# A change to a kernel

A Trainium2 kernel in Tile. Each change is traced through the code before it is run; then its result is given, and at the end why.

## The inputs

From the reference program:

~~~python
D_MODEL = 1024
BATCH = 1
SEQ = 1024
DEPTH = 2
HEAD_DIM = 64
EPS = 1e-6
NEG_INF = -1e30
A_HEADS = 8
A_BRANCHES = ((128, 1), (512, 4), (2048, 16))
T5_BUCKETS = 32
T5_MAX_DIST = 1024
B_HEADS = 8
B_Q_RANK = 768
B_KV_RANK = 256
B_NOPE = 64
B_ROPE = 32
B_V = 64
ROPE_BASE = 10000.0
ATTN_BLOCK = 128
C_GROUPS = 8
C_GROUP_W = 64
C_CHUNK = 128
C_WIDTH = C_GROUPS * C_GROUP_W
D_HEADS = 8
GRID_W = 64
NA_ROWS = 8
NA_COLS = 16
FFN_HIDDEN = -(-8 * D_MODEL // (3 * 256)) * 256
A_WIDTH = A_HEADS * HEAD_DIM
D_WIDTH = D_HEADS * HEAD_DIM
EVEN_IN = 3 * A_WIDTH + B_Q_RANK + B_KV_RANK + B_ROPE
EVEN_MIX = A_WIDTH + B_HEADS * B_V
ODD_IN = 2 * C_WIDTH + 3 * D_WIDTH
ODD_MIX = C_WIDTH + D_WIDTH
N_EVEN = (DEPTH + 1) // 2
N_ODD = DEPTH // 2
kernel_name = 'hybrid_dilated_mla_gmlp_natten_encoder'
_drawn_inputs = setup_inputs
def setup_inputs(seed: int = 0) -> dict:
    key = jax.random.key(seed)
    ks = jax.random.split(key, 20)
    def nrm(k, shape, scale):
        return jax.random.normal(k, shape, jnp.float32) * scale
    def gain(k, shape):
        return 1.0 + 0.05 * jax.random.normal(k, shape, jnp.float32)
    return {
        'x': nrm(ks[0], (BATCH, SEQ, D_MODEL), 1.0),
        't5_bias': nrm(ks[1], (T5_BUCKETS, A_HEADS), 0.2),
        'norm_mix': gain(ks[2], (DEPTH, D_MODEL)),
        'norm_ffn': gain(ks[3], (DEPTH, D_MODEL)),
        'ev_w_in': nrm(ks[4], (N_EVEN, D_MODEL, EVEN_IN), D_MODEL ** -0.5),
        'ev_q_gain': gain(ks[5], (N_EVEN, B_Q_RANK)),
        'ev_kv_gain': gain(ks[6], (N_EVEN, B_KV_RANK)),
        'ev_w_uq': nrm(ks[7], (N_EVEN, B_Q_RANK, B_HEADS * (B_NOPE + B_ROPE)), B_Q_RANK ** -0.5),
        'ev_w_ukv': nrm(ks[8], (N_EVEN, B_KV_RANK, B_HEADS * (B_NOPE + B_V)), B_KV_RANK ** -0.5),
        'ev_w_out': nrm(ks[9], (N_EVEN, EVEN_MIX, D_MODEL), EVEN_MIX ** -0.5),
        'od_w_in': nrm(ks[10], (N_ODD, D_MODEL, ODD_IN), D_MODEL ** -0.5),
        'od_v_gain': gain(ks[11], (N_ODD, C_WIDTH)),
        'od_w_s': nrm(ks[12], (N_ODD, C_GROUPS, C_CHUNK, C_CHUNK), C_CHUNK ** -0.5),
        'od_b_s': nrm(ks[13], (N_ODD, C_GROUPS, C_CHUNK), 0.1),
        'od_rpb': nrm(ks[14], (N_ODD, D_HEADS, 2 * NA_ROWS - 1, 2 * NA_COLS - 1), 0.2),
        'od_w_out': nrm(ks[15], (N_ODD, ODD_MIX, D_MODEL), ODD_MIX ** -0.5),
        'ffn_w_gu': nrm(ks[16], (DEPTH, D_MODEL, 2 * FFN_HIDDEN), D_MODEL ** -0.5),
        'ffn_w_down': nrm(ks[17], (DEPTH, FFN_HIDDEN, D_MODEL), FFN_HIDDEN ** -0.5),
        'final_gain': gain(ks[18], (D_MODEL,)),
    }
def setup_inputs(seed=0):
    import zlib
    import numpy as np
    out = dict(_drawn_inputs(seed))
    spreads = {}
    factors = {'ev_q_gain': 8.0,
     'ev_kv_gain': 8.0,
     'od_v_gain': 42.95,
     'od_rpb': 46.394,
     't5_bias': 8.0,
     'norm_ffn': 5.379,
     'od_b_s': 21.325}
    for name, (base, spread) in spreads.items():
        noise = np.random.default_rng([zlib.crc32(name.encode()), seed]).standard_normal(out[name].shape)
        drawn = base * np.exp(spread * noise) if base else spread * noise
        out[name] = __import__('jax').numpy.asarray(drawn.astype(out[name].dtype))
    for name, factor in factors.items():
        out[name] = (out[name] * factor).astype(out[name].dtype)
    return out
~~~

## The kernel

This version passes the check below. Parts that the changes do not touch are left out, as marked.

~~~python
import numpy as np
from contextlib import ExitStack
import concourse.bass as bass
import concourse.tile as tile
from concourse import mybir
F32 = mybir.dt.float32
F32R = mybir.dt.float32r
AF = mybir.ActivationFunctionType
ALU = mybir.AluOpType
AX = mybir.AxisListType
PSUM = bass.MemoryType.PSUM
P = 128
S = 1024
D = 1024
KC = 8
HID = 2816
EPS = 1e-6
BIG = 1e30
SHARE = {("a1", 2): ("T1h", 0), ("b1", 2): ("T1h", 1024), ("a1", 3): ("T1l", 0), ("b1", 3): ("T1l", 1024),
         ("a1", 4): ("T3l", 0), ("b1", 4): ("T3l", 512), ("b3", 0): ("T3l", 1024), ("a2", 0): ("T3h", 0),
         ("b2", 0): ("T3h", 1024), ("a2", 1): ("T0h", 0), ("b2", 1): ("T0h", 1024), ("b3", 1): ("T0l", 0),
# ... lines 22 to 32 stand in the diff
        self.tc, self.nc, self.I, self.out = tc, tc.nc, I, out
        self.dbg = dbg or {}
        self.uid = 0
        self.wdone = 0
        self.ahead = False
# ... lines 38 to 40 left out
    def t(self, pool, shape, dt, tag, bufs=None):
        return pool.tile(shape, dt, tag=tag, name=self.name(tag), bufs=bufs)
    def dma(self, eng, dst, src):
        dst = dst if dst.dtype == F32 else dst.bitcast(F32)
        src = src if src.dtype == F32 else src.bitcast(F32)
        eng.dma_start(dst, src)
    def split(self, hi, lo, src, scale=None, eng=None):
        nc = self.nc
        if scale is None:
            nc.scalar.activation(hi, src, AF.Copy)
            (eng or nc.vector).tensor_tensor(lo, src, hi.bitcast(F32), ALU.subtract)
        else:
            nc.scalar.activation(hi, src, AF.Copy, scale=scale)
            nc.vector.scalar_tensor_tensor(lo, src, scale, hi.bitcast(F32), ALU.mult, ALU.subtract)
    def mm3(self, ps, l, r, start, stop):
        mm = self.nc.tensor.matmul
        mm(ps, lhsT=l[0], rhs=r[0], start=start, stop=False)
        mm(ps, lhsT=l[0], rhs=r[1], start=False, stop=False)
        mm(ps, lhsT=l[1], rhs=r[0], start=False, stop=stop)
    def wload(self, ring, src, kcn, n):
        nc = self.nc
        raw = self.t(ring, [P, 2, 512], F32, "raw", bufs=self.raw_bufs)
# ... lines 63 to 69 left out
        else:
            nc.sync.dma_start(r, src)
        self.split(h, l, r)
        return h, l
    def rstd_from_ssq(self, pool, ssq, n, w=1):
# ... lines 75 to 92 stand in the diff
        return h
    def to_T(self, ps, h, hT, t, nk=KC):
        nc = self.nc
        pt = self.t(ps, [P, nk, P], F32, "b")
        for k in range(nk):
            nc.tensor.transpose(pt[:, k], h[:, k * P:(k + 1) * P], self.ident)
        sl = slice(t * P, (t + 1) * P)
        self.split(hT[0][:, :nk, sl], hT[1][:, :nk, sl], pt)
    def bcast_row(self, dst, src_row):
        n = src_row.shape[-1]
        self.nc.sync.dma_start(dst, bass.AP(src_row.tensor, src_row.offset, [[0, P], [1, n]]))
    def consts(self, ctx):
        tc, nc, I = self.tc, self.nc, self.I
        cp = self.cp = ctx.enter_context(tc.tile_pool(name="cp", bufs=1))
        self.ident = self.t(cp, [P, P], F32, "ident")
        self.bsel = self.t(cp, [96, 3, P], F32R, "bsel")
# ... lines 109 to 118 stand in the diff
        self.dma(nc.sync, self.ident, I["ident"])
        self.dma(nc.sync, self.bmask, I["c_bmask"])
        e = self.t(wk, [P, 8, 2, 64], F32R, "evv").bitcast(F32).rearrange("p a b c -> p (a b c)")
        o1, b0 = e[:, :P], e[:96, P:4 * P].rearrange("p (a b) -> p a b", a=3)
        nc.vector.memset(o1, 1.0)
# ... lines 124 to 126 left out
    def skew(self, src, dst, heads):
        for h in heads:
            row = src[h]
            self.dma(self.nc.sync, dst[h], bass.AP(row.tensor, row.offset, [[0, P], [1, 1024]]))
    def layer0_in(self, mixT):
        tc, nc, I = self.tc, self.nc, self.I
# ... lines 133 to 144 left out
        tt_ = nc.vector.tensor_tensor
        cP, ps = self.pool("l0ps", 4, space=PSUM)
        cF, pf = self.pool("l0f", side="right")
        rbc = self.t(pf, [P, S], F32, "rbc")
        self.open_slots()
        self.cHB, self.pHB = self.pool("atb", 2)
        craw = [self.t(self.pHB, [P, 2048], F32, "bPh", bufs=2) for i in range(2)]
        cB1 = self.open_B("right", self.pHB)
        self.open_T((("bV", "bX"), ("bQ", "bQ"), ("bK", "bK"), ("bPh", "bPh")), self.pHB)
# ... lines 154 to 160 stand in the diff
                x = self.t(wk, [P, D], F32, "xt") if n == 0 else rbc
            elif n % 2 == 0:
                xs.append(self.t(self.rA, [P, 2048], F32, "raw", bufs=2))
                x = xs[-1][:, :D]
            else:
                x = xs[-1][:, D:]
# ... lines 167 to 169 left out
        gain = self.t(wk, [P, D], F32, "gain")
        self.bcast_row(gain, I["norm_mix"][0])
# ... lines 172 to 175 left out
        def load_v(u):
# ... lines 177 to 179 left out
            for a in range(2):
                s = self.slot()
                self.split(s[0], s[1], raw[:, a * 1024:(a + 1) * 1024])
                for b in range(2):
                    ws.append([y[:, b * 512:(b + 1) * 512] for y in s])
        def load_c(u):
# ... lines 186 to 188 left out
            self.split(*w, raw)
        def proj(t, extra):
            sl = slice(t % 4 * P, (t % 4 + 1) * P)
            pb = self.t(ps, [P, 1024], F32, "b")
            for c0, n, w in ((0, 512, lambda k: ws[k]), (512, 288, lambda k: [y[:, k] for y in wc])):
                for k in range(8):
                    if t < 4:
                        l = [y[:, k, sl] for y in o["B1"]]
                    elif k < 4:
                        l = [y[:, k] for y in extra]
                    else:
                        l = [y[:, k - 4, sl] for y in o["B2"]]
                    self.mm3(pb[:, c0:c0 + n], l, w(k), k == 0, k == 7)
            rows = slice(t * P, (t + 1) * P)
            ev = self.t(wk, [P, 8, 2, 64], F32R, "evv")
            self.split(ev[:, :, 0], ev[:, :, 1], pb[:, :512].rearrange("p (h d) -> p h d", d=64))
            self.dma(nc.sync, self.vS[rows].rearrange("p h d -> p (h d)"), ev.rearrange("p h l d -> p (h l d)"))
# ... lines 206 to 218 stand in the diff
                load_v(1)
                load_c(0)
                load_c(1)
            if 0 < n < 7:
                nx = load_x(n + 1)
            if prev is not None:
                proj(*prev)
            prev = (t, extra)
        proj(*prev)
        self.close(cS)
        cW = self.open_wk(False)
        wk = self.wk
        sacc = self.t(wk, [P, S], F32, "sacc")
        first = [True, True]
        def emit_c(base):
            def f(i, j, c, later):
                nb = c.shape[-1] // 512
                for b in range(nb):
# ... lines 237 to 240 left out
                    if first[j]:
                        first[j] = False
                        nc.scalar.activation(d, s, AF.Square)
                    else:
                        sq = self.t(wk, [P, 512], F32, "sq", bufs=2)
                        nc.scalar.activation(sq, s, AF.Square)
                        nc.gpsimd.tensor_tensor(d, d, sq, ALU.add)
            return f
        def emit_qk(dst, scale):
            def f(i, j, c, later):
                ev = self.t(wk, [P, 2, 2, 512], F32R, "ev")
                self.split(ev[:, 0], ev[:, 1], c.rearrange("p (b n) -> p b n", b=2), scale)
# ... lines 253 to 271 left out
        def values(ts):
            e = self.t(wk, [P, 8, 288], F32R, "pc").rearrange("p a b -> p (a b)")
            for i, t in enumerate(ts):
# ... lines 275 to 278 left out
                self.split(e4[:, :, 0], e4[:, :, 1], pb[:, :512].rearrange("p (h d) -> p h d", d=64))
# ... lines 280 to 287 left out
        def cq(k, raw, w):
            g = gq[:, k:k + 1]
            nc.scalar.activation(w[0], raw, AF.Copy, scale=g)
            nc.vector.scalar_tensor_tensor(w[1], raw, g, w[0].bitcast(F32), ALU.mult, ALU.subtract)
            cqT.append(w)
# ... lines 293 to 303 left out
        def early2():
# ... lines 305 to 308 left out
            self.split(*st["wr"], raw)
# ... lines 310 to 325 left out
        cW, wk = self.pool("l0d")
# ... lines 327 to 329 left out
        def emit_T(pb, dst, j):
            ev = evt()
            self.split(ev[0], ev[1], pb)
# ... lines 333 to 338 left out
        for i in range(2):
            nc.gpsimd.tensor_tensor(rt[:, i], rt[:, i], rbc, ALU.mult)
# ... lines 341 to 345 left out
        self.split(*[x[:, :4] for x in wu], uq_raw("bQ", 512, 0, 512))
        st["r0"] = 512
        self.split(*[x[:, 4:] for x in wu], uq_raw("bV", 256, 0, 512))
        wh = [[x[:, a] for x in wu] for a in range(6)]
# ... lines 350 to 353 left out
        for x, (u, v, op) in enumerate(((0, 1, ALU.subtract), (1, 0, ALU.add))):
            tt_(a, p1, rt[:, u], ALU.mult)
            tt_(b, p2, rt[:, v], ALU.mult)
            tt_(a, a, b, op)
            ev = evt()
            self.split(ev[0], ev[1], a)
# ... lines 360 to 362 left out
        self.ps = ps
        for j in range(4):
            if j == 1:
                S_ = self.att_st[0]
# ... lines 367 to 373 left out
            tt_(a, pb, rbc, ALU.mult)
            emit_T(a, self.qbS, j)
        self.close(cU, cF, cW, cQ, cP)
    def t5_tables(self, ps_):
        tc, nc, I = self.tc, self.nc, self.I
# ... lines 379 to 386 left out
        ps = self.t(ps_, [P, 1024], F32, "b")
# ... lines 388 to 390 left out
        nc.vector.scalar_tensor_tensor(lc, ps[:8], -1.0, lc, ALU.mult, ALU.add)
        self.dma(nc.sync, self.r5, lc)
    def rpb_tables(self):
        tc, nc, I = self.tc, self.nc, self.I
# ... lines 395 to 399 left out
        nc.gpsimd.tensor_scalar(r, r, -1.0, None, ALU.mult)
        self.dma(nc.sync, self.rp, r)
    def kv_norm(self, wk):
        nc, I = self.nc, self.I
        tt_ = nc.vector.tensor_tensor
# ... lines 405 to 410 left out
        ssq = self.t(wk, [P, 8], F32, "ssq8")
        for t in range(8):
            junk = self.t(wk, [P, 512], F32, "sq", bufs=2)
            nc.scalar.activation(junk[:, :256], pc[:, t, :256], AF.Square, accum_out=ssq[:, t:t + 1])
        r = self.rstd_from_ssq(wk, ssq, 256, 8)
        for t in range(8):
            nc.vector.scalar_tensor_tensor(pc[:, t, :256], pc[:, t, :256], r[:, t:t + 1], gk, ALU.mult, ALU.mult)
# ... lines 418 to 420 left out
        tt_(kr[:, :, :16], x1, c, ALU.mult)
        tt_(tm[:, :, :16], x2, s, ALU.mult)
        tt_(kr[:, :, 16:], x1, s, ALU.mult)
        tt_(tm[:, :, 16:], x2, c, ALU.mult)
        tt_(kr[:, :, :16], kr[:, :, :16], tm[:, :, :16], ALU.subtract)
        tt_(kr[:, :, 16:], kr[:, :, 16:], tm[:, :, 16:], ALU.add)
        return pc, kr
    def kv_turn(self, wk, ps, ck, pc, kr):
        nc = self.nc
        for k in range(3):
            m = P if k < 2 else 32
            pt = self.t(ps, [P, S], F32, "b")
            for t in range(8):
                nc.tensor.transpose(pt[:m, t * P:(t + 1) * P], pc[:, t, k * P:(k + 1) * P] if k < 2 else kr[:, t], self.ident)
            if k < 2:
                self.split(ck[0][:, k], ck[1][:, k], pt)
            else:
                ev = self.t(wk, [P, 2, 1024], F32R, "ev")
                self.split(ev[:m, 0], ev[:m, 1], pt[:m])
                for i in range(2):
                    self.dma(nc.sync, self.kpS[i], ev[:m, i])
    def q_rstd(self, wk, ps, sacc):
        nc = self.nc
        one = self.ones.bitcast(F32)
        pb = self.t(ps, [P, S], F32, "b")
        for t in range(8):
            nc.tensor.matmul(pb[:, t:t + 1], lhsT=sacc[:, t * P:(t + 1) * P], rhs=one[:, :1], start=True, stop=True)
        return self.rstd_from_ssq(wk, pb[:, :8], 768, 8)
    def q_factor(self, ps, sacc, r, rbc):
        nc = self.nc
        for t in range(8):
            nc.vector.tensor_scalar(sacc[:, t * P:(t + 1) * P], self.ident, r[:, t:t + 1], -QB_SCALE, ALU.mult, ALU.mult)
        pb = self.t(ps, [P, S], F32, "b")
        for h in range(2):
            sl = slice(h * 512, h * 512 + 512)
            nc.tensor.matmul(pb[:, sl], lhsT=self.ones.bitcast(F32), rhs=sacc[:, sl], start=True, stop=True)
# ... lines 457 to 464 left out
    def proj_T(self, ps, ws, c, hT, per=None, m=P):
        pb = self.t(ps, [P, S], F32, "b")
        n = len(ws)
        for half in range(2):
# ... lines 469 to 474 left out
    def proj_N(self, out, ws, hT, t, n=512):
        sl = slice(t * P, (t + 1) * P)
        for k, (h, l) in enumerate(ws):
            self.mm3(out, (hT[0][:, k, sl], hT[1][:, k, sl]), (h[:, :n], l[:, :n]), k == 0, k == len(ws) - 1)
    def proj_v(self, wk, ps, ws, hT, t, dst, bufs=2, tag="evv"):
        pb = self.t(ps, [P, 1024], F32, "b")
# ... lines 481 to 493 left out
        nc, I = self.nc, self.I
        self.bV = self.t(self.pHB, [P, 2, KC, P], F32R, "bV", bufs=1)
        self.bX = self.t(self.pHB, [P, 2048], F32, "bX", bufs=1)
# ... lines 497 to 507 left out
    def layer0_attention(self):
        tc = self.tc
        with tc.tile_pool(name="at", bufs=2, reuse_waits="tile") as wk, \
             tc.tile_pool(name="atps", bufs=3, space=PSUM, reuse_waits="tile") as ps:
# ... lines 512 to 514 left out
    def pair_units(self, j, mixT):
# ... lines 516 to 518 left out
        for hd in range(2):
# ... lines 520 to 523 left out
            elif hd == 0:
                fin = self.att_fin.pop()
# ... lines 526 to 547 left out
        wk = self.wk
# ... lines 549 to 553 left out
        nc, rA = self.nc, self.rA
# ... lines 555 to 572 left out
    def dil_unit(self, S_, h, part, g):
        nc, wk, ps = self.nc, self.wk, self.ps
# ... lines 575 to 582 left out
        tiles, biases = [], []
# ... lines 584 to 609 left out
        for tt, t, j0, j1 in tiles:
            nc.scalar.activation(sb[:, tt, j0:j1], sb[:, tt, j0:j1], AF.Exp, scale=-1.0,
                                 bias=st[:, part, 0, hd, t:t + 1], accum_out=st[:, part, 1, hd, t:t + 1])
        yield
        wk, ps = self.wk, self.ps
# ... lines 615 to 619 left out
        pt = (self.t(wk, [P, 8, P], F32R, "aPh"), self.t(wk, [P, 8, P], F32R, "aPl"))
        self.split(pt[0], pt[1], tp)
# ... lines 622 to 625 left out
        if part == 0:
            t0 = 4 * g
            for p0, n, ch in ((1, 2, t0), (5, 2, t0 + 2), (3, 2, t0 + 1), (0, 1, (t0 - 1) % 8), (7, 1, t0 + 3)):
                c0 = (p0 // 2) * P
                mms.append((pv[:, c0:c0 + n * P], V1[:, ch], slice(p0, p0 + n)))
        else:
            for cc in range(2):
                for kc in range(2):
                    p0 = cc * 4 + kc * 2
                    mms.append((pv[:, cc * 256:(cc + 1) * 256], V2[:, kc, 2 * g + cc], slice(p0, p0 + 2)))
        for i, (o, v, pp) in enumerate(mms):
            for l in range(2):
                first = (i == 0 if part == 0 else i % 2 == 0) and l == 0
                last = (i == 4 if part == 0 else i % 2 == 1) and l == 1
                nc.tensor.matmul(o, lhsT=v, rhs=pt[l][:, pp], start=first, stop=last)
# ... lines 641 to 645 left out
    def halves(self, dst, pv, hd):
        nc = self.nc
        mine, other = slice(64 * hd, 64 * hd + 64), slice(64 - 64 * hd, 128 - 64 * hd)
        if self.hv:
            self.hv.append(self.hv.pop(0))
# ... lines 651 to 653 left out
        nc.scalar.activation(tmp[mine], pv[other], AF.Copy)
# ... lines 655 to 673 left out
    def mla_unit(self, S_, h, t):
        nc, wk, ps = self.nc, self.wk, self.ps
# ... lines 676 to 683 left out
        for half in range(2):
            ks = slice(half * 512, half * 512 + 512)
# ... lines 686 to 689 left out
        nc.scalar.activation(pr, pr, AF.Exp, scale=-1.0, bias=st[:, 0, hd, t:t + 1],
                             accum_out=st[:, 1, hd, t:t + 1])
# ... lines 692 to 695 left out
        if t % 2 == 0:
            S_["pt"] = (self.t(self.pHB, [P, KC, 256], F32R, "bPh"), self.t(self.pHB, [P, KC, 256], F32R, "bPl"))
        pt = S_["pt"]
        xs = slice((t % 2) * P, (t % 2 + 1) * P)
        self.split(pt[0][:, :, xs], pt[1][:, :, xs], tp, eng=nc.gpsimd if t in () else None)
# ... lines 701 to 708 left out
        for kc in range(KC):
            for l in range(2):
                nc.tensor.matmul(o, lhsT=V[:, kc], rhs=pt[l][:, kc], start=(kc == 0 and l == 0),
# ... lines 712 to 716 left out
    def pair_finish(self, S_, j, mixT, parts=(0, 1, 2)):
        T = {}
        nc = self.nc
        tt_ = nc.vector.tensor_tensor
        def gather():
# ... lines 722 to 728 left out
            tt_(Xe, s1.unsqueeze(1).to_broadcast([P, 4, 32]), self.mask4.unsqueeze(2).to_broadcast([P, 4, 32]), ALU.mult)
# ... lines 730 to 736 left out
        def factors():
# ... lines 738 to 748 left out
            if 0 in parts:
                tt_(mc, sv[:, 0, 0], sv[:, 1, 0], ALU.min)
                tt_(dd, mc.unsqueeze(1).to_broadcast([P, 2, 16]), sv[:, :, 0], ALU.subtract)
                nc.scalar.activation(f, dd, AF.Exp)
                tt_(ad, f, sv[:, :, 1], ALU.mult)
                tt_(mc, ad[:, 0], ad[:, 1], ALU.add)
                nc.vector.reciprocal(mc, mc)
                tt_(f, f, mc.unsqueeze(1).to_broadcast([P, 2, 16]), ALU.mult)
# ... lines 757 to 761 left out
            tt_(FH[:, 1], Fv, FH[:, 0].bitcast(F32), ALU.subtract)
            pf = self.t(ps, [P, 512], F32, "m", bufs=2)
            nc.tensor.transpose(pf[:96, :P], FH.rearrange("p a x -> p (a x)").bitcast(F32), self.ident)
            RT = T["RT"] = self.t(wk, [96, 8, P], F32R, "fRT", bufs=1)
            tt_(RT, pf[:96, :P].unsqueeze(1).to_broadcast([96, 8, P]), self.bmask.unsqueeze(2).to_broadcast([96, 8, P]),
                ALU.mult)
            yield
        def apply():
# ... lines 770 to 772 left out
            for g in range(2):
                gs = slice(g * 512, (g + 1) * 512)
                for x in parts:
                    sf = (S_["s1"][g], S_["s2"][:, gs], S_["sB"][g])[x]
                    pb = self.t(ps, [P, 512], F32, "m", bufs=2)
                    nc.tensor.matmul(pb, lhsT=self.bsel[:, x], rhs=T["RT"][:, 4 * g:4 * g + 4], start=True, stop=True)
                    tt_(mixT[1][:, j, gs] if x == 2 else sf, sf, pb, ALU.mult)
# ... lines 780 to 783 left out
    def pool(self, name, bufs=1, side=None, space=None):
# ... lines 785 to 799 left out
        self.cR, self.rA = self.pool("rA")
        self.rB = self.pT = self.hv = None
        self.slots = 0
# ... lines 803 to 808 left out
    def tiles_B(self, p1=None, pool=None):
        pB = self.pB_ if pool is None else pool
        p1 = p1 or pB
        o = self.ops = {}
        o["B1"] = (self.t(p1, [P, 8, 512], F32R, "B1h"), self.t(p1, [P, 8, 512], F32R, "B1l"))
        o["B2"] = [self.t(pool, [P, 4, 512], F32R, "bPl") if pool else self.t(pB, [P, 4, 512], F32R, "B2" + n) for n in "hl"]
# ... lines 815 to 819 left out
    def tiles_T(self, tags=None, pool=None):
        for i in range(4):
            self.ops[i] = [self.t(pool, [P, 4, 512], F32R, tags[i][j], bufs=1 if i == 0 else 2) if pool else
                           self.t(self.pT if i in (1, 2) else self.pT3, [P, 4, 512], F32R, f"T{i}{n}") for j, n in enumerate("hl")]
    def slot(self):
        n = self.slots
        self.slots += 1
        if self.rB is not None and self.rB is self.pT and n % 6 >= 4:
            t = self.t(self.pT, [P, 2, 1024], F32R, f"T2{'hl'[n % 6 - 4]}")
            return t[:, 0], t[:, 1]
        if self.rB is not None and n % 6 >= 4:
# ... lines 831 to 834 left out
    def load_rows(self, rows, get):
        raw = self.t(self.rA, [P, 2048], F32, "raw", bufs=2).rearrange("p (a n) -> p a n", a=2)
        self.dma(self.nc.sync, raw, rows.rearrange("(a p) n -> p a n", p=P))
        out = []
        for a in range(2):
            hi, lo = get()
# ... lines 841 to 900 stand in the diff
            m = (self.t(wk, [P, 4, P], F32R, "mh", bufs=2), self.t(wk, [P, 4, P], F32R, "ml", bufs=2))
            for ks in (slice(0, 3), slice(3, 4)) if n < parts else (slice(0, 4),):
                self.split(m[0][:, ks], m[1][:, ks], msrc[:, ks, sl], eng=nc.gpsimd)
            pb = self.t(ps, [P, 2, 512], F32, "b")
            if out is not None and n == 7:
                self.last_tile(wk, m, ws, pb, x, gain, out[sl])
                break
            for k in range(4):
                if k == 2 and n >= 2 and out is None:
                    finish(hist.pop(0))
                for cc in range(2):
                    self.mm3(pb[:, cc], (m[0][:, k], m[1][:, k]),
                             [w[:, cc * 512:cc * 512 + 512] for w in ws[k]], k == 0, k == 3)
# ... lines 914 to 920 stand in the diff
            first(finish, *hist)
        self.close(c)
    def last_tile(self, wk, m, ws, pb, x, gain, out):
        nc = self.nc
        h = self.t(wk, [P, D], F32, "nh", bufs=2)
        ss = self.t(wk, [P, 2], F32, "ss2")
        cs = [slice(cc * 512, cc * 512 + 512) for cc in range(2)]
        for cc in range(2):
# ... lines 929 to 931 left out
            nc.scalar.activation(h[:, cs[cc]], x[:, cs[cc]], AF.Square, accum_out=ss[:, cc:cc + 1])
        ssq = self.t(wk, [P, 1], F32, "ssq", bufs=4)
        nc.vector.tensor_tensor(ssq, ss[:, 0:1], ss[:, 1:2], ALU.add)
        r = self.rstd_from_ssq(wk, ssq, D)
        for cc in range(2):
            nc.vector.scalar_tensor_tensor(h[:, cs[cc]], x[:, cs[cc]], r, gain[:, cs[cc]], ALU.mult, ALU.mult)
            self.dma(nc.sync, out[:, cs[cc]], h[:, cs[cc]])
    def out_proj(self, W, mix, xsrc, xdst, gain_row, first, xpart=None):
        nc = self.nc
        (cMB, mB), (cMA, mA) = mix
        cPs, ps = self.pool("ops", 4, space=PSUM)
        if xpart is None:
            xpart = self.tc.dram_tile([S, D], F32, name=self.name("xp"))
            cZ, z = self.pool("z0")
            w0 = self.w0
            for t in range(8):
                sl = slice(t * P, (t + 1) * P)
                x = self.t(z, [P, D], F32, "xt", bufs=3)
                self.dma(nc.sync, x, xsrc[sl])
                m = (self.t(z, [P, 4, P], F32R, "mh", bufs=2), self.t(z, [P, 4, P], F32R, "ml", bufs=2))
                self.split(m[0], m[1], mA[:, :, sl])
# ... lines 953 to 958 left out
                self.dma(nc.sync, xpart[sl], x)
# ... lines 960 to 967 left out
    def lead(self, blocks):
        self.ahead = True
        self.slots = 0
        for i in blocks[0].order[:3]:
            blocks[0].combo(i, blocks[1])
        self.ahead = False
        self.wdone = 3
    def run_wino(self, blocks, ahead):
        items = [(n, i) for n, b in enumerate(blocks) for i in b.order]
        done = self.wdone
        for p, (b, i) in enumerate(items):
            while done < len(items) and done <= p + ahead:
# ... lines 980 to 988 left out
    def gate_up_blocks(self, layer, ps):
        W = self.I["ffn_w_gu"][layer]
        return [Block(self, ps, W, (st * 256, HID + st * 256), True, *([FIRST] if st == 0 else [])) for st in range(11)]
    def open_wk(self, ring=True):
        c, wk = self.pool("wk")
        self.wk = wk
        self.rB = wk if ring else None
        return c
    def ffn(self, layer, cPs, ps, blocks, xin, xdst, gain_row, first=None, out=None):
        nc, tc = self.nc, self.tc
        hS = tc.dram_tile([HID, S], F32, name=self.name("hS"))
        xpart = tc.dram_tile([S, D], F32, name=self.name("xp"))
        Wd = self.I["ffn_w_down"][layer]
        cW = self.open_wk()
        wk = self.wk
# ... lines 1004 to 1008 left out
        x = [self.t(self.pB_, [P, 4, D], F32, "B1" + n) for n in "hl"]
        cZ, z = self.pool("z2")
        self.rB, self.slots = self.pT, 2
        cM, mp = self.pool("ms", side="right")
        msrc = self.t(mp, [P, 4, S], F32, "msrc")
        self.down(ps, z, x, xin, hS, Wd, xpart if out is None else None,
# ... lines 1015 to 1021 left out
        if out is None:
            self.tiles_B()
            self.tiles_T()
        self.tail(ps, w1, msrc, xpart if out is None else x, xdst, gain_row, first and (lambda *a: first(ps, *a)), out)
        self.close(cM)
        if out is not None:
            self.close(self.cT3, self.cT, self.cB)
    def down(self, ps, z, x, xin, hS, W, xpart, extra):
# ... lines 1030 to 1033 left out
        tiles, strm, w, pbs = {}, {}, {}, {}
# ... lines 1035 to 1043 left out
        def tile_(name, g):
            n = groups[g][1]
            if (name, g) not in tiles:
                if g < 2 and name in ("a1", "b1"):
                    if ("raw", g) not in tiles:
                        tiles["raw", g] = self.t(self.rA, [P, 2048], F32, "raw", bufs=2)
                    t = tiles["raw", g][:, (name == "b1") * 1024:(name == "b1") * 1024 + 1024]
                    tiles[name, g] = t.rearrange("p (a n) -> p a n", n=512)
                elif (name, g) in SHARE:
# ... lines 1053 to 1057 left out
        def load(p, g):
            if p == 1:
                l = (("a1", hS, 0, 0), ("b1", W, 0, 0))
            elif p == 7:
                l = (("a2", hS, 0, 1), ("b2", W, 0, 1), ("b3", W, 1, 1))
            elif p == 2:
                l = (("a1", hS, 1, 0), ("b1", W, 1, 0))
            elif p in (5, 4):
# ... lines 1066 to 1075 left out
        def prep(p, g):
# ... lines 1077 to 1080 left out
            elif p == 7:
                a, b = [shared("B2l")[:, y:y + n * 512].rearrange("p (a n) -> p a n", n=512) for y in (0, 1024)]
                pool(a, a1, a2, ALU.subtract)
                dve(b, b3, b2, ALU.subtract)
            elif p == 5:
                a, b = a2, b2
                pool(a2, a2, strm[p, g], ALU.add)
                dve(b2, b2, b1, ALU.subtract)
            elif p == 6:
                a, b = a2, b2
                pool(a2, a2, a1, ALU.subtract)
                dve(b2, b3, b2, ALU.subtract)
            elif p == 3:
                a, b = a2, b3
                pool(a2, a1, a2, ALU.subtract)
            else:
                a, b = strm[p, g], b2
                dve(b2, b1, b2, ALU.subtract)
            ops = []
            for y in (a, b):
                s = [v[:, :n * 512].rearrange("p (a n) -> p a n", n=512) for v in self.slot()]
                self.split(s[0], s[1], y)
                ops.append(s)
            w[p, g] = ops
        def mm(p, g):
# ... lines 1106 to 1108 left out
            A, B = w.pop((p, g))
# ... lines 1110 to 1116 left out
        def post(p):
            for h in range(2):
                pb = pbs[p][h]
                if p == 1:
                    nc.scalar.activation(s[h], pb, AF.Copy)
                elif p == 6:
# ... lines 1123 to 1128 left out
                if xpart is not None and p in (3, 4):
# ... lines 1130 to 1132 left out
        for n, (p, g) in enumerate(items):
# ... lines 1134 to 1140 left out
            if g == len(groups) - 1:
                post(p)
                if p == 1:
                    extra()
    def silu_emit(self, wk, hS, st):
        nc = self.nc
        S_ = {"n": [0, 0]}
        def emit(i, j, c, later):
# ... lines 1149 to 1152 left out
            def fin():
                nc.vector.tensor_tensor(d, d, c[:, 512:], ALU.mult)
                S_["n"][i] += 1
                if S_["n"][i] == 2:
                    r = (2 * st + i) * P
                    self.dma(nc.sync, hS[r:r + P], S_["h"][:, i])
# ... lines 1159 to 1164 left out
    def layer1(self, cPs, ps, blk, xsrc):
        tc, nc, I = self.tc, self.nc, self.I
# ... lines 1167 to 1171 left out
        wk = self.wk
# ... lines 1173 to 1209 left out
        wk = self.wk
# ... lines 1211 to 1216 left out
        gain = self.t(wk, [P, 512], F32, "ggain")
        self.bcast_row(gain, I["od_v_gain"][0])
        mv = self.t(wk, [P, 8, 2], F32, "gmv")
        def norm_v():
# ... lines 1221 to 1224 left out
            r = self.rstd_from_ssq(wk, mv[:, :, 1], 1, 8)
            for t in range(8):
                nc.vector.tensor_scalar(V[:, t], V[:, t], mv[:, t, 0:1], r[:, t:t + 1], ALU.subtract, ALU.mult)
                nc.gpsimd.tensor_tensor(V[:, t], V[:, t], gain, ALU.mult)
# ... lines 1229 to 1232 left out
        xpart = tc.dram_tile([S, D], F32, name=self.name("xp"))
# ... lines 1234 to 1236 left out
    def half_units(self, W, mA, xsrc, xpart):
        nc = self.nc
        w, hx = [], []
        def unit(t):
            if t == 0:
                w.extend(self.load_rows(W[0:256], self.slot) + self.load_rows(W[256:512], self.slot))
            sl = slice(t * P, (t + 1) * P)
            if t == 0:
                hx.append(self.t(self.pB_, [P, 2, D], F32, "B2h"))
            x = hx[0][:, t % 2]
            self.dma(nc.sync, x, xsrc[sl])
            m = self.nm
            self.split(m[0], m[1], mA[:, :, sl])
# ... lines 1250 to 1256 left out
            self.dma(nc.sync, xpart[sl], x)
            yield
        return [unit(t) for t in range(8)]
    def gmlp_units(self, V, U, mixA):
        nc, I = self.nc, self.I
        bs = self.gbs
        w = []
        def setup():
# ... lines 1265 to 1268 left out
            self.split(w[0], w[1], raw)
        def gate(g):
# ... lines 1271 to 1274 left out
            self.split(v[0], v[1], V[:, :, gs])
# ... lines 1276 to 1278 left out
            nc.vector.scalar_tensor_tensor(V[:, :, gs], pb, bs[:, g:g + 1], U[:, :, gs], ALU.add, ALU.mult)
            yield
            yield
        def turn(t):
            yield
            pt = self.t(self.ps, [P, 4, P], F32, "m", bufs=3)
            for k in range(4):
                nc.tensor.transpose(pt[:, k], V[:, t, k * P:(k + 1) * P], self.ident)
            nc.scalar.activation(mixA[:, :, t * P:(t + 1) * P], pt, AF.Copy)
# ... lines 1288 to 1290 left out
    def natten_ahead(self, ps, mixT):
# ... lines 1292 to 1302 left out
        for i in (0, 3):
            t = [self.t(self.pT3, [P, 2048], F32, f"T{i}{n}") for n in "hl"]
            self.nB.append([y[:, :1152].rearrange("p (a n) -> p a n", a=3) for y in t])
            self.nS += [y[:, 1152:1920].rearrange("p (a n) -> p a n", a=2) for y in t]
        self.nat, self.ps, self.pre = [], ps, True
        for j in range(4):
            st = {}
            for hd in range(2):
                for cb in range(4):
                    self.nat.append(self.nat_unit(st, 2 * j + hd, cb))
            self.nat.append(self.nat_finish(st, j, mixT))
# ... lines 1314 to 1316 left out
    def natten(self, gm, half):
        pools = [self.pool("nt" + n) for n in "ad"]
        self.pA, self.pD = [p for _, p in pools]
        cp, ps = self.pool("ntps", 3, space=PSUM)
        self.ps = ps
# ... lines 1322 to 1325 left out
        self.pipeline(self.weave(units, gm, half), (0, 2, 3))
        self.hv = None
        self.close(cp, *[c for c, _ in reversed(pools)])
    @staticmethod
    def weave(units, gm, half):
        out = []
        for i, u in enumerate(units):
            out.append(u)
            if i < 8:
                out += gm[2 * i:2 * i + 2]
            elif i in HALVES:
                out.append(half.pop(0))
        return out + half
    def nat_load(self, S_, h):
        nc, wk = self.nc, self.wk
        hs = slice(h * 64, (h + 1) * 64)
        W = self.nW[h % 2]
        off = self.rpk.offset + h * P * 1024 + 160 + 95
# ... lines 1344 to 1364 left out
    def nat_unit(self, S_, h, cb):
        nc, ps = self.nc, self.ps
# ... lines 1367 to 1380 left out
        for f in range(2):
            t = cb * 2 + f
            sp.append(b[:, f] if self.pre else self.t(ps, [P, 512], F32, "s", bufs=2))
# ... lines 1384 to 1386 left out
        for f in range(2):
# ... lines 1388 to 1390 left out
            nc.scalar.activation(sb[:, f], sb[:, f], AF.Exp, scale=-1.0, bias=st[:, 0, hd, t:t + 1],
                                 accum_out=st[:, 1, hd, t:t + 1])
        yield
        ps = self.ps
        pt = (self.t(self.pA, [P, 6, P], F32R, "nPh", bufs=2), self.t(self.pA, [P, 6, P], F32R, "nPl", bufs=2))
        for u, cs in enumerate((((0, 0), (0, 1), (1, 0)), ((0, 2), (1, 1), (1, 2)))):
# ... lines 1397 to 1399 left out
            self.split(pt[0][:, 3 * u:3 * u + 3], pt[1][:, 3 * u:3 * u + 3], tp)
        yield
        ps = self.ps
# ... lines 1403 to 1406 left out
        for i, (oo, rg, pos, n) in enumerate(mms):
            for l in range(2):
                nc.tensor.matmul(oo, lhsT=V[:, rg, cb, hd * P:(hd + 1) * P], rhs=pt[l][:, pos:pos + n],
# ... lines 1410 to 1414 left out
    def nat_finish(self, S_, j, mixT):
        nc, wk, ps = self.nc, self.wk, self.ps
        yield
        yield
        tt_ = nc.vector.tensor_tensor
# ... lines 1420 to 1423 left out
        tt_(FH[:, 1, :16], r, FH[:, 0, :16], ALU.subtract)
# ... lines 1425 to 1430 left out
        tt_(RT, pf[:96, :P].unsqueeze(1).to_broadcast([96, 8, P]), self.bmask.unsqueeze(2).to_broadcast([96, 8, P]),
            ALU.mult)
        for g in range(2):
            pb = self.t(ps, [P, 512], F32, "m", bufs=3)
            nc.tensor.matmul(pb, lhsT=self.bsel[:, 0], rhs=RT[:, 4 * g:4 * g + 4], start=True, stop=True)
            v = "d (b r j) -> d b r j"
            d = mixT[1][:, j].rearrange("d (r b j) -> d b r j", r=16, b=4)[:, 2 * g:2 * g + 2]
# ... lines 1438 to 1444 stand in the diff
        self.k, self.ps, self.W, self.cols, self.turned, self.order = k, ps, W, cols, turned, order
        self.raw = self.after = None
        self.hooks = {}
        self.nb = len(cols)
        self.n = 512 * self.nb
        self.c, self.s, self.pb, self.later, self.todo = {}, {}, {}, [], []
    def load(self):
        k = self.k
        self.raw = []
        for half in range(2):
            r = k.t(k.rA, [P, 2048], F32, "raw", bufs=2).rearrange("p (b a n) -> p b a n", b=2, n=256)
            for b in range(self.nb):
                k.dma(k.nc.sync, r[:, b], self.W[half * 512:(half + 1) * 512, self.cols[b]:self.cols[b] + 256]
                      .rearrange("(a p) n -> p a n", p=P))
            self.raw.append(r)
    def a(self, j, half):
        r = self.raw[half]
# ... lines 1462 to 1466 left out
    def combo(self, i, nxt):
        k = self.k
        nc, a, v = k.nc, self.a, self.v
        if self.raw is None:
            self.load()
        hi, lo = [y[:, :self.n] for y in k.slot()]
        tt_ = nc.vector.tensor_tensor
        s = self.s
        new = lambda: k.t(k.wk, [P, 1024], F32, "sr", bufs=2)[:, :self.n]
# ... lines 1476 to 1478 left out
        elif i == 2:
            src = a(0, 1)
        elif i == 6:
            s[3], s[2] = new(), new()
            tt_(v(s[3]), a(0, 0), a(1, 0), ALU.subtract)
            tt_(v(s[2]), a(1, 1), v(s[3]), ALU.subtract)
            k.split(hi, lo, s[2])
            tt_(v(s[2]), a(0, 1), v(s[2]), ALU.subtract)
        elif i == 7:
            k.split(hi, lo, s[3])
        elif i == 4:
            src = a(1, 1)
            nc.scalar.activation(v(hi), src, AF.Copy, scale=-1.0)
# ... lines 1492 to 1498 stand in the diff
            k.split(hi, lo, s[2])
        if src is not None:
            k.split(v(hi), v(lo), src, eng=nc.gpsimd if self.order == FIRST and i in (1, 2) else None)
        self.c[i] = (hi, lo)
        if i == [j for j in self.order if j in (4, 5, 6)][-1] and nxt is not None and nxt.raw is None:
            nxt.load()
    def mm(self, i, middle=None):
        k = self.k
        pb = k.t(self.ps, [P, 1024], F32, "b")
        self.pb[i] = pb
        key, k0 = self.OP[i]
        op, c = k.ops[key], self.c[i]
        if self.turned:
            for b in range(self.nb):
                if b and middle:
                    middle()
                for kk in range(4):
                    sl = slice((b * 4 + kk) * P, (b * 4 + kk + 1) * P)
                    k.mm3(pb[:, b * 512:b * 512 + 512], [x[:, sl] for x in c], [x[:, k0 + kk] for x in op],
# ... lines 1518 to 1526 left out
    def post(self, i):
        later, self.later = self.later, []
        self.todo.append(i)
# ... lines 1530 to 1541 left out
    def post1(self, i):
        k, pb, s = self.k, self.pb[i][:, :self.n], self.s
        add = lambda o, x: k.nc.vector.tensor_tensor(o, x, pb, ALU.add)
        new = lambda tag: k.t(k.wk, [P, 1024], F32, tag)[:, :self.n]
        if i == 1:
            s["1"] = new("s1")
            k.nc.scalar.activation(s["1"], pb, AF.Copy)
        elif i == 2:
# ... lines 1550 to 1552 left out
        elif i == 6:
            s["2"] = new("u2")
            add(s["2"], s["1"])
        elif i == 7:
            s["3"] = new("u3")
            add(s["3"], s["2"])
        elif i == 4:
# ... lines 1560 to 1563 left out
        elif i == 5:
# ... lines 1565 to 1572 left out
def build(tc, I, out, dbg=None, upto=99):
# ... lines 1574 to 1579 left out
    with ExitStack() as ctx:
# ... lines 1581 to 1583 left out
        for n in "BA":
            c, p = k.pool("mix" + n, side="right")
            mix.append((c, k.t(p, [P, 4, S], F32, "mix" + n)))
# ... lines 1587 to 1591 left out
        x1, x2, x3 = [tc.dram_tile([S, D], F32, name=f"x{i}") for i in range(3)]
# ... lines 1593 to 1607 left out
        cPs, ps = k.out_proj(I["ev_w_out"], mix, I["x"], x1, I["norm_ffn"][0], first_ffn(0))
# ... lines 1609 to 1613 left out
        cPs, ps = k.out_proj(I["od_w_out"], mix, x2, x3, I["norm_ffn"][1], first_ffn(1), xpart)
# ... lines 1615 to 1624 left out
def constants():
# ... lines 1626 to 1647 left out
    rt = np.stack([np.tile(co.T, (8, 1)), np.tile(si.T, (8, 1))], 1)
# ... lines 1649 to 1655 left out
    for half in range(2):
        for ty, cb in enumerate((0, 1, 3)):
            kb = (0, 8, 24, 32)[cb]
            r = 8 * half + np.arange(8)
            r0 = np.clip(r - 4, 0, 8)
            kr = 4 * half + np.arange(12)
# ... lines 1662 to 1666 left out
            nm[:, :, half, ty] = np.where(rok[:, None, :, None] & cok[None, :, None, :], 0, BIG)
# ... lines 1668 to 1679 left out
def host_arrays(inputs):
    a = {n: np.ascontiguousarray(v) for n, v in inputs.items()}
    a["x"] = a["x"].reshape(S, D)
# ... lines 1683 to 1691 left out
    a["od_b_s"] = np.ascontiguousarray(a["od_b_s"][0].T)
    a["ev_q_gain"] = np.ascontiguousarray(a["ev_q_gain"][0].reshape(6, P).T)
# ... lines 1694 to 1697 left out
def kernel(**inputs):
# ... lines 1699 to 1702 left out
    arrays, I = {}, {}
    for name, a in host.items():
        arrays[f"in_{name}_dram"] = a
        I[name] = nc.dram_tensor(f"in_{name}_dram", a.shape, mybir.dt.from_np(a.dtype), kind="ExternalInput").ap()
    out = nc.dram_tensor("out_0_dram", (S, D), F32, kind="ExternalOutput").ap()
# ... lines 1708 to 1710 left out
    return r.results[0]["out_0_dram"].reshape(1, S, D)
~~~

## The check

Each version is built for the chip and then run in the instruction-level simulator with its race detector on. The run must end, and the outputs must be finite and agree with the reference within bounds. A version can fail by a data race, a semaphore race, a deadlock, NaN or inf, wrong values, a read of memory that it has not written, or a refusal by the build. The simulator fills memory that was never written with NaN and refuses most reads of bytes that still belong to an earlier tile. Tile gives a tile its slot at its first write; tiles of one tag take their slots in the order in which the code first writes them, while other ready work may be reordered; a deadlock over slots is found when the kernel is built.

## Change 1, to the kernel above

~~~diff
--- before.py
+++ after.py
@@ -22,11 +22,7 @@
          ("a2", 2): ("T0l", 1024)}
 PARTS = 2
 HALVES = (8, 11, 14, 17, 20, 23, 26, 32)
-VIAP = (6, 7)
 NPRE = 3
-HPS = (3,)
-HPO = 200
-HPW = 300
 QB_SCALE = 96.0 ** -0.5
 class K:
     def __init__(self, tc, I, out, dbg=None):
@@ -75,18 +71,12 @@
         nc = self.nc
         r = self.t(pool, [P, w], F32, "rs_r")
         (nc.gpsimd if w == 1 else nc.vector).tensor_scalar(r, ssq, 1.0 / n, EPS, ALU.mult, ALU.add)
-        nc.gpsimd.tensor_tensor(r, r, self.half[:, :w], ALU.pow)
+        nc.gpsimd.tensor_tensor(r, r, self.mhalf[:, :w], ALU.pow)
         return r
-    def norm_pre(self, wk, xt, gain, junk=None):
+    def norm_pre(self, wk, xt, gain):
         nc = self.nc
         h = self.t(wk, [P, D], F32, "nh", bufs=2)
         ssq = self.t(wk, [P, 1], F32, "ssq", bufs=4)
-        if junk is not None:
-            nc.scalar.activation(junk, xt, AF.Square, accum_out=ssq)
-            nc.gpsimd.tensor_tensor(h, xt, gain, ALU.mult)
-            r = self.rstd_from_ssq(wk, ssq, D)
-            nc.scalar.activation(h, h, AF.Copy, scale=r)
-            return h
         nc.scalar.activation(h, xt, AF.Square, accum_out=ssq)
         r = self.rstd_from_ssq(wk, ssq, D)
         nc.vector.scalar_tensor_tensor(h, xt, r, gain, ALU.mult, ALU.mult)
@@ -109,10 +99,8 @@
         self.bmask = self.t(cp, [96, 8], F32, "bmask")
         self.zero = self.t(cp, [P, 1], F32, "zero")
         nc.vector.memset(self.zero, 0.0)
-        self.eps = self.t(cp, [P, 1], F32, "eps")
-        nc.vector.memset(self.eps, EPS)
-        self.half = self.t(cp, [P, 8], F32, "half")
-        nc.vector.memset(self.half, -0.5)
+        self.mhalf = self.t(cp, [P, 8], F32, "mhalf")
+        nc.vector.memset(self.mhalf, -0.5)
         self.ones = self.t(cp, [P, P], F32R, "ones")
     def load_consts(self, wk):
         tc, nc, I = self.tc, self.nc, self.I
@@ -154,7 +142,6 @@
         o = self.ops
         cS, wk = self.pool("l0s")
         order = (0, 1, 4, 2, 5, 3, 6, 7)
-        self.rwb = 2
         xs = []
         def load_x(n):
             if n < 2:
@@ -206,13 +193,13 @@
             pc = self.t(wk, [P, 288], F32, "pct")
             nc.scalar.activation(pc, pb[:, 512:800], AF.Copy)
             self.dma(nc.sync, self.pcS[rows], pc)
-        raws, prev = {}, None
+        prev = None
         for n, t in enumerate(order):
             if n:
                 x = nx
             h = self.norm_pre(wk, x, gain)
             extra = (self.t(wk, [P, 4, P], F32R, "xh"), self.t(wk, [P, 4, P], F32R, "xl")) if t >= 4 else None
-            self.ops_tile(wk, ps, h, t, raws, extra)
+            self.ops_tile(wk, ps, h, t, extra)
             if n == 0:
                 nx = load_x(1)
                 load_v(0)
@@ -841,60 +828,48 @@
             self.split(hi, lo, raw[:, a])
             out.append((hi, lo))
         return out
-    def ops_tile(self, wk, ps, h, t, raws, extra=None):
+    def ops_tile(self, wk, ps, h, t, extra=None):
         nc, o = self.nc, self.ops
         tt_ = nc.vector.tensor_tensor
         pt = self.t(ps, [P, 8, P], F32, "b")
         for k in range(8):
             nc.tensor.transpose(pt[:, k], h[:, k * P:(k + 1) * P], self.ident)
         sl = slice(t % 4 * P, (t % 4 + 1) * P)
+        raw = [y[:, :, sl].bitcast(F32) for y in o[3]]
         if t < 4:
-            raw = raws[t] = self.t(wk, [P, 8, P], F32, "rw", bufs=self.rwb)
-            nc.scalar.activation(raw, pt, AF.Copy)
-            nc.scalar.activation(o["B1"][0][:, :, sl], pt, AF.Copy)
-            tt_(o["B1"][1][:, :, sl], raw, o["B1"][0][:, :, sl].bitcast(F32), ALU.subtract)
+            self.split(o["B1"][0][:, :, sl], o["B1"][1][:, :, sl], pt)
+            for i in range(2):
+                nc.scalar.activation(raw[i], pt[:, 4 * i:4 * i + 4], AF.Copy)
             return
-        raw = raws.pop(t - 4)
         if extra:
             self.split(extra[0], extra[1], pt[:, :4])
         T = [self.t(wk, [P, 4, P], F32, "tt", bufs=2) for i in range(2)]
-        tt_(T[0], pt[:, :4], raw[:, :4], ALU.subtract)
+        tt_(T[0], pt[:, :4], raw[0], ALU.subtract)
         tt_(T[1], pt[:, 4:], T[0], ALU.subtract)
-        def fin(i, x):
-            eng = nc.gpsimd if i >= 3 else nc.vector
-            nc.scalar.activation(o[i][0][:, :, sl], x, AF.Copy)
-            eng.tensor_tensor(o[i][1][:, :, sl], x, o[i][0][:, :, sl].bitcast(F32), ALU.subtract)
-        nc.scalar.activation(o["B2"][0][:, :, sl], pt[:, 4:], AF.Copy)
-        tt_(o["B2"][1][:, :, sl], pt[:, 4:], o["B2"][0][:, :, sl].bitcast(F32), ALU.subtract)
         for i in range(2):
-            x = raw[:, 4 * i:4 * i + 4]
-            nc.gpsimd.tensor_tensor(x, T[1], x, ALU.subtract)
-        fin(1, T[1])
-        fin(0, T[0])
-        for i in range(2):
-            fin(2 + i, raw[:, 4 * i:4 * i + 4])
+            nc.gpsimd.tensor_tensor(raw[i], T[1], raw[i], ALU.subtract)
+        for i, x in ((0, T[0]), (1, T[1]), (2, raw[0])):
+            self.split(o[i][0][:, :, sl], o[i][1][:, :, sl], x)
+        nc.scalar.activation(o[3][0][:, :, sl], raw[1], AF.Copy)
+        nc.gpsimd.tensor_tensor(o[3][1][:, :, sl], raw[1], raw[0], ALU.subtract)
+        self.split(o["B2"][0][:, :, sl], o["B2"][1][:, :, sl], pt[:, 4:])
     def tail(self, ps, ws, msrc, xpart, xdst, gain_row, first=None, out=None, parts=0):
         nc = self.nc
         c, wk = self.pool("tlw")
         gain = self.t(wk, [P, D], F32, "gain")
         self.bcast_row(gain, gain_row)
-        raws = {}
         self.wk = wk
-        self.rwb = 2
         order = range(8) if out is not None else (0, 1, 4, 2, 5, 3, 6, 7)
         hist = []
         def finish(p):
             if out is not None:
                 self.dma(nc.sync, out[p[0] * P:(p[0] + 1) * P], p[1])
-            elif p[0] in HPS:
-                with self.tc.high_priority(offset=HPO):
-                    self.ops_tile(wk, ps, p[1], p[0], raws)
             else:
-                self.ops_tile(wk, ps, p[1], p[0], raws)
+                self.ops_tile(wk, ps, p[1], p[0])
         for n, t in enumerate(order):
             sl = slice(t * P, (t + 1) * P)
             if out is None:
-                x = self.t(wk, [P, D], F32, "xt", bufs=2)
+                x = self.t(wk, [P, D], F32, "xt", bufs=3)
                 self.dma(nc.sync, x, xpart[sl])
             else:
                 x = xpart[t // 4][:, t % 4]
@@ -914,7 +889,7 @@
             nc.vector.tensor_tensor(x, x, pb.rearrange("p c n -> p (c n)"), ALU.add)
             if xdst is not None:
                 self.dma(nc.sync, xdst[sl], x)
-            hist.append((t, self.norm_pre(wk, x, gain, pb.rearrange("p c n -> p (c n)") if n in VIAP else None)))
+            hist.append((t, self.norm_pre(wk, x, gain)))
             if out is not None:
                 finish(hist.pop())
         if out is None:
@@ -1438,7 +1413,7 @@
             tt_(d, S_["s"][:, g * 512:(g + 1) * 512].rearrange(v, b=2, r=16), pb.rearrange(v, b=2, r=16), ALU.mult)
         yield
 LAST = (1, 2, 6, 7, 5, 4, 3)
-FIRST = (1, 2, 5, 6, 7, 4, 3)
+FIRST = (1, 2, 5, 4, 6, 7, 3)
 class Block:
     OP = {1: ("B1", 0), 2: ("B1", 4), 6: (1, 0), 7: (2, 0), 4: (3, 0), 5: (0, 0), 3: ("B2", 0)}
     def __init__(self, k, ps, W, cols, turned, order=(1, 2, 6, 7, 4, 5, 3)):
@@ -1492,7 +1467,7 @@
             nc.vector.scalar_tensor_tensor(v(lo), src, -1.0, v(hi).bitcast(F32), ALU.mult, ALU.subtract)
             src = None
         elif i == 5:
-            s[1] = k.t(k.wk, [P, 1024], F32, *(("sr", 2) if not k.ahead else ("sx", 1)))[:, :self.n]
+            s[1] = k.t(k.wk, [P, 1024], F32, *(("sr", 2) if not k.ahead else ("xt", 3)))[:, :self.n]
             tt_(v(s[1]), a(1, 0), a(1, 1), ALU.add)
             k.split(hi, lo, s[1])
         else:
~~~

### Trace

1. The diff in order:
- Constants: drops `VIAP`, `HPS`, `HPO`, `HPW`.
- `rstd_from_ssq`: the exponent operand becomes `self.mhalf`.
- `norm_pre`: loses the `junk` branch.
- `consts`: drops `eps`; `half` becomes `mhalf`, [P, 8], filled with -0.5.
- `layer0_in`: drops `self.rwb`, `raws` and that argument of `ops_tile`.
- `ops_tile`: the raw transposed activations move from tag `rw` into the slices of `o[3]`; the operand writes are reordered.
- `tail`: drops high priority and the PSUM scratch; `xt` goes from 2 to 3 buffers.
- `FIRST`: goes from 1,2,5,6,7,4,3 to 1,2,5,4,6,7,3.
- `combo(5)` ahead: tag `sx`, 1 buffer, becomes tag `xt`, 3 buffers.

2. Who writes `mhalf` before `pow` reads it? `nc.vector.memset(self.mhalf, -0.5)` fills all 8 columns and the read takes `[:, :w]` with w 1 or 8. The bytes and value are those of the old `half`. Both printed `norm_pre` callers, `layer0_in` and `tail`, match the new signature. A use of `self.half` or `self.eps` in lines left out cannot be checked.

3. Is the arithmetic in `ops_tile` kept? `raw[0]` is the hi tile of `o[3]` and `raw[1]` its lo tile, each [P,4,128] at `sl`. For t=0, columns 0:128 receive `pt[:, 0:4]` and `pt[:, 4:8]`. For t=4 the same slice gives T0 = pt[:4]-raw0, T1 = pt[4:]-T0, and each raw becomes T1-raw. The split into `o[2]` reads `raw[0]`. Then `activation(o[3][0][:, :, sl], raw[1], AF.Copy)` overwrites `raw[0]`, and the last subtraction `raw[1], raw[0]` reads the new hi. That is lo = x - hi, with output and first input at the same addresses. Tile orders the write over `raw[0]` behind the split. The values equal the old `fin` results. GpSimd touches SBUF only.

4. Does each slice survive between its two visits? The order 0,1,4,2,5,3,6,7 visits 0 before 4, 1 before 5, 2 before 6 and 3 before 7, in disjoint 128-column ranges. The values do not clash.

5. Which slots does `o[3]` take, and when? In `layer0_in`, `open_T((... ("bPh", "bPh")), self.pHB)` gives both tiles of `o[3]` the tag `bPh`, and `tiles_T` gives them `bufs=2`. The same tag and pool already carry `craw = [self.t(self.pHB, [P, 2048], F32, "bPh", bufs=2) for i in range(2)]`. So four tiles, each 8192 bytes per partition, share two slots, and order of first write decides.

6. The old trips: n=0 (t=0) wrote the `rw` tile, then `load_c(0)` and `load_c(1)` ran. Their name, count and `self.split(*w, raw)` fit the two `craw` tiles; the lines that bind `raw` and start its DMA are left out. `o[3]` was first written at n=2, t=4. Thus `craw[0]` and `craw[1]` took the slots, were read by the splits into `wc`, and released them before `o[3]` needed them.

7. The new trips: at n=0, `ops_tile(wk, ps, h, 0, None)` runs before `load_c`. Its loop `nc.scalar.activation(raw[i], pt[:, 4 * i:4 * i + 4], AF.Copy)` is the first write to `o[3]` hi for i=0 and lo for i=1. Both `bPh` slots are taken. `load_c(0)` then needs a third slot. Reordering of ready work does not exchange first writes within one tag.

8. Can `o[3]` be released before `craw` is needed? Its remaining slices are written at t=1, 2, 3 and finished at t=4 to 7, and `OP` 4 reads it later still. Reaching t=7 requires PSUM tag `b`, with 4 slots. In the loop, its order of first writes is pt0, pt1, pb0, pt4, pb1, pt2, pb4, pt5, pb2, pt3. Each `pb` in `proj` begins with the 512 columns that need `ws`, then its columns 512:800 need `wc`. `wc` needs `load_c`, whose input waits for `bPh`. So pb0, pb1, pb4 and pb2 can be started but none released: four slots held. pt3 at n=5 gets none, `ops_tile` for 3, 6 and 7 never completes, and `o[3]` is never released. Other resources such as `evv` might stop it sooner, with the same cycle.

9. Could the hidden lines break this? If `craw` were first written in lines 172 to 175, before the loop, `craw` would own the slots and the ready splits would free them for `o[3]`. Nothing printed shows such an early load; the placing of `load_c` beside `load_v` at n=0, with a `raw` of its own, points to the load being inside. That leaves a residual doubt only.

10. Does `tail` have the same trouble? There `tiles_T()` draws `T3h` and `T3l` from `pT3`, whose earlier users in `down` finish before these writes. The printed lines show no `craw`-like tile first written between t=0 and t=7. With `xt` at 3, `s[1]` takes [P,1024] F32, the same shape as x, and earlier x tiles release after `norm_pre` and their store.

11. Does the new `FIRST` break a combination? Combo 5 builds `s[1]`, combo 4 reads `a(1, 1)`, combo 6 builds `s[3]` and `s[2]`, 7 splits `s[3]`, and 3 splits the final `s[2]`. The last of 4, 5, 6 is now 6, the last reader of `raw`, so `nxt.load()` stays after it. Post 4 now precedes post 7; whether `post` holds it back lies in lines left out.

12. The strongest finding is the cycle of steps 5 to 8: `o[3]` takes both `bPh` slots at t=0, while its release depends through `proj` and PSUM on weights staged in that tag. Slot assignment occurs at build, before any value could be wrong. The forecast is a deadlock found by the build, with doubt only over the unseen first write of `craw`.

Verdict before the run: it deadlocks (chance of passing: 12 in 100).

### Result

The version deadlocked.

~~~text
DeadlockException: Deadlock detected!
Tile bPh_8_91 (needed by I-179, InstDMACopy from kernel.py::42) is waiting for a slot of tag 'bPh' of pool 'atb' (bufs=2); all of that tag's slots are held by bPh_20_106, bPh_21_107.
Tile b_81_471 (needed by I-472, InstMatmult from kernel.py::53) is waiting for a slot of tag 'b' of pool 'l0ps' (bufs=4); all of that tag's slots are held by b_51_207, b_62_300, b_70_378, b_78_443.
Tile xh_76_441 (needed by I-452, InstActivation from kernel.py::46) is waiting for a slot of tag 'xh' of pool 'l0s' (bufs=1); all of that tag's slots are held by xh_57_270.
Tile raw_120_855 (needed by I-856, InstDMACopy from kernel.py::42) is waiting for a slot of tag 'raw' of pool 'rA' (bufs=2); all of that tag's slots are held by raw_119_852, raw_88_547.
Tile nh_103_698 (needed by I-700, InstActivation from kernel.py::80) is waiting for a slot of tag 'nh' of pool 'l0s' (bufs=2); all of that tag's slots are held by nh_84_527, nh_92_605.
Tile wh_121_858 (needed by I-860, InstActivation from kernel.py::46) is waiting for a slot of tag 'wh' of pool 'rA' (bufs=4); all of that tag's slots are held by wh_37_161, wh_39_165, wh_42_171, wh_44_175.
Tile bV_289_1865 (needed by I-1866, InstDMACopy from kernel.py::42) is waiting for a slot of tag 'bV' of pool 'atb' (bufs=1); all of that tag's slots are held by bV_14_100.
Tile bX_292_1871 (needed by I-1872, InstDMACopy from kernel.py::42) is waiting for a slot of tag 'bX' of pool 'atb' (bufs=1); all of that tag's slots are held by bX_15_101.
If the tiles on a line above must be live at the same time, raise bufs= for their tag or give some of them another tag.
  line 1683, in kernel: with tile.TileContext(nc) as tc:
~~~

## Trying a fix

Steps 5 to 8 found it: `bPh_8_91` is `craw[0]`, needed by `load_c(0)`'s DMA, while `bPh_20_106` and `bPh_21_107` are `o[3]`. The other lines likely follow. As long as both share the two slots of `bPh`, a repair must stage `craw` before `ops_tile` writes `o[3]`; moving both `load_c` calls adds no memory.

~~~diff
--- before.py
+++ after.py
@@ -200,4 +200,7 @@
             h = self.norm_pre(wk, x, gain)
             extra = (self.t(wk, [P, 4, P], F32R, "xh"), self.t(wk, [P, 4, P], F32R, "xl")) if t >= 4 else None
+            if n == 0:
+                load_c(0)
+                load_c(1)
             self.ops_tile(wk, ps, h, t, extra)
             if n == 0:
@@ -205,6 +208,4 @@
                 load_v(0)
                 load_v(1)
-                load_c(0)
-                load_c(1)
             if 0 < n < 7:
                 nx = load_x(n + 1)
~~~

Both `craw` tiles now take the `bPh` slots first. Their splits into `wc` need no result of `ops_tile`, so they release the slots before `o[3]` is written at t=0, and `proj` can free its PSUM tiles. The patch adds no tile. The remaining risk is a fault the deadlock hid: the new `FIRST` order against the left-out `post`, or the `xt` tag shared with `combo(5)`. It is moderate. Chance of passing: 77 in 100.

The patched version was refused by the build.

~~~text
DOES NOT COMPILE: [INTERNAL_ERROR] [NCC_INLA001] Unhandled exception with message: === BIR verification failed ===
Reason: Instruction output is consumed by FP32r matmult I-1014 but is not rounded to FP32r
Instruction: I-162
Opcode: Activation
Instruction Source: (Activation: I-162)Source Kernel "kernel:"File "kernel.py",line 843
Output index: 0
Argument AP:
Access Pattern: [[2048,128],[512,4],[1,128]]
Offset: 0
Memory Location: {bPh_20_106}@SB<0,52960>(128x8192)#Internal DebugInfo: <bPh_20_106||[128, 4, 512]>
[cut]
~~~

### A second try, on top of the first

The first patch closed the deadlock, and a second fault that it hid now shows. The message names I-162, an `Activation` at line 843 that writes `bPh_20_106`, offset 0, as not rounded to FP32r though matmul I-1014 consumes that tile. This is `nc.scalar.activation(raw[i], pt[:, 4 * i:4 * i + 4], AF.Copy)` at t=0: 4 rows of 128 at pitch 512. The change set it off with `raw = [y[:, :, sl].bitcast(F32) for y in o[3]]`, which parks unrounded F32 in F32R tiles; the subtraction into `raw[i]` repeats the slip. The later rounded write does not excuse it, and rounding the parked value would lose bits. It needs its own F32 tile, so `rw` returns with two buffers. The `load_c` calls then go back, since `o[3]` is first written at t=4.

~~~diff
--- before.py
+++ after.py
@@ -28,4 +28,5 @@
     def __init__(self, tc, I, out, dbg=None):
         self.tc, self.nc, self.I, self.out = tc, tc.nc, I, out
+        self.raws = {}
         self.dbg = dbg or {}
         self.uid = 0
@@ -200,7 +201,4 @@
             h = self.norm_pre(wk, x, gain)
             extra = (self.t(wk, [P, 4, P], F32R, "xh"), self.t(wk, [P, 4, P], F32R, "xl")) if t >= 4 else None
-            if n == 0:
-                load_c(0)
-                load_c(1)
             self.ops_tile(wk, ps, h, t, extra)
             if n == 0:
@@ -208,4 +206,6 @@
                 load_v(0)
                 load_v(1)
+                load_c(0)
+                load_c(1)
             if 0 < n < 7:
                 nx = load_x(n + 1)
@@ -837,5 +837,8 @@
             nc.tensor.transpose(pt[:, k], h[:, k * P:(k + 1) * P], self.ident)
         sl = slice(t % 4 * P, (t % 4 + 1) * P)
-        raw = [y[:, :, sl].bitcast(F32) for y in o[3]]
+        if t < 4:
+            self.raws[t] = self.t(wk, [P, 8, P], F32, "rw", bufs=2)
+        rw = self.raws[t] if t < 4 else self.raws.pop(t - 4)
+        raw = [rw[:, :4], rw[:, 4:]]
         if t < 4:
             self.split(o["B1"][0][:, :, sl], o["B1"][1][:, :, sl], pt)
@@ -853,5 +856,5 @@
             self.split(o[i][0][:, :, sl], o[i][1][:, :, sl], x)
         nc.scalar.activation(o[3][0][:, :, sl], raw[1], AF.Copy)
-        nc.gpsimd.tensor_tensor(o[3][1][:, :, sl], raw[1], raw[0], ALU.subtract)
+        nc.gpsimd.tensor_tensor(o[3][1][:, :, sl], raw[1], o[3][0][:, :, sl].bitcast(F32), ALU.subtract)
         self.split(o["B2"][0][:, :, sl], o["B2"][1][:, :, sl], pt[:, 4:])
     def tail(self, ps, ws, msrc, xpart, xdst, gain_row, first=None, out=None, parts=0):
~~~

Every write to `o[3]` in `ops_tile` is now a rounded F32R output, and `craw` again precedes it in `bPh`. The order 0,1,4,2,5,3,6,7 keeps at most two `rw` tiles live. In `tail`, `xt` at three buffers equals the former two plus `sx`, so the space likely returns to the first kernel's total. The first run got past slot assignment with the new `FIRST` order; its values, through the left-out `post`, remain the main risk. Chance of passing: 84 in 100.

The patched version passed the check.

The run confirms that with the raw activations in their own `rw` tiles both the slot cycle and the rounding refusal are gone. That cures the fault for the check; the patched version was not run on a chip. It gives up parking the raws in `o[3]`, and keeps `mhalf`, `FIRST` and `xt`. In the second try, "The first run got past slot assignment" is true only of the first patch's run; the run of change 1 itself stopped there. That `load_c(0)` issues the waiting load was inferred, because the lines that bind `raw` and start its DMA are left out. The `rw` tile was not tested with the `load_c` calls where the first try put them.

## Why change 1 failed

The rule for the first fault stands in the check: a slot is given at first write, and the tiles of one tag follow code order. Before the change `o[3]` was first written at t=4, after both `load_c` calls, so `craw` took the two slots and could free them.

The PSUM part of the cycle differs from step 8. Counting tile names, the four `b` slots are likely held by the projections of t=0, 1 and 4 and by the transpose tile of t=5. The last stays because its `xh` tile waits for the single slot kept for the projection of t=4. The projection of t=2 is the first tile refused.

The second fault has its own rule, shown by the build's refusal: an activation's or a subtraction's write into a tile that an FP32r matmul consumes has to be rounded to FP32r. A `bitcast(F32)` view leaves that write unrounded, even if a rounded one replaces its data later. The separate F32 `rw` tile had kept such writes out of `o[3]`.

On a chip. The build stops while the instructions are being ordered, so no program exists and nothing reaches a chip.

The trace in hindsight. The forecast of a deadlock was right, and steps 5 to 7 decided it. Step 8 is false in "pb0, pb1, pb4 and pb2 can be started": by the names, the fourth holder is the transpose tile of t=5, and the projection of t=2 is the first refused. Its "pt3 at n=5 gets none" holds; pt3 comes behind that refused tile. It left out the single `xh` slot that pins the transpose tile.

Steps 6 and 9 inferred where `craw` is loaded from left-out lines; I-179, numbered after wh_44_175, supports them, and the first try bears them out. Step 3 weighed the values in the parked tile but not the rounding that the build asks of its writers, so it missed the second fault. The patched version keeps `mhalf`, the new `FIRST` and the `xt` tag with 3 buffers, so the doubts of steps 2 and 11 and the `xt` part of step 10 caused no failure there. It does not test the rest of step 10, since its `tail` uses `rw` again.

To carry over. When a change parks data early in a tile that exists already, list every tile sharing its tag and slots, and check that the earlier first write does not take the last free slot ahead of a tile whose data is needed before the parked tile can be released. Check also that the tile's other use, such as an FP32r matmul operand, allows the parked data's writes.
